# A change to a kernel

A Trainium2 kernel in raw Bass. Each change is traced through the code before it is run; then its result is given, and at the end why.

## The inputs

From the reference program:

~~~python
D_MODEL = 1024
BATCH = 1
SEQ = 512
DEPTH = 2
DEC_BATCH = 8
DEC_SEQ = 8
PAST_LEN = 4096
PAGE_SIZE = 128
N_MIXERS = 2
N_HGRN_LAYERS = (DEPTH + 1) // 2
N_S5_LAYERS = DEPTH // 2
HGRN_HEAD_DIM = 128
HGRN_HEADS = D_MODEL // HGRN_HEAD_DIM
HGRN_CHUNK = 32
S5_GROUP_CH = 16
S5_GROUPS = D_MODEL // S5_GROUP_CH
S5_STATE = 64
S5_DT_MIN = 1e-3
S5_DT_MAX = 1e-1
D_FF = 2816
MACARON_SCALE = 0.5
EPS = 1e-6
GATE_FLOOR = 1e-30
kernel_name = "hgrn2_s5_macaron_hybrid_step"
_drawn_inputs = setup_inputs
def setup_inputs(seed: int = 0) -> dict:
    key = jax.random.key(seed)
    ks = iter(jax.random.split(key, 32))
    f32 = jnp.float32
    def nrm(shape, scale):
        return jax.random.normal(next(ks), shape, f32) * scale
    def gain(shape):
        return 1.0 + nrm(shape, 0.02)
    D, F = D_MODEL, D_FF
    G, GC, P = S5_GROUPS, S5_GROUP_CH, S5_STATE
    H, K = HGRN_HEADS, HGRN_HEAD_DIM
    NA, NB = N_HGRN_LAYERS, N_S5_LAYERS
    return {
        "x_prompt": nrm((BATCH, SEQ, D), 1.0),
        "x_sample": nrm((DEC_BATCH, DEC_SEQ, D), 1.0),
        "state_hgrn": nrm((NA, DEC_BATCH, H, K, K), 0.3),
        "state_s5_re": nrm((NB, DEC_BATCH, G, P), 0.1),
        "state_s5_im": nrm((NB, DEC_BATCH, G, P), 0.1),
        "ln_ffn1": gain((DEPTH, D)),
        "ffn1_w_in": nrm((DEPTH, D, 2 * F), D ** -0.5),
        "ffn1_w_out": nrm((DEPTH, F, D), F ** -0.5),
        "ln_mix": gain((DEPTH, D)),
        "ln_ffn2": gain((DEPTH, D)),
        "ffn2_w_in": nrm((DEPTH, D, 2 * F), D ** -0.5),
        "ffn2_w_out": nrm((DEPTH, F, D), F ** -0.5),
        "hgrn_lb_logits": nrm((DEPTH, D), 0.1),
        "hgrn_w_in": nrm((NA, D, 4 * D), D ** -0.5),
        "hgrn_gnorm": gain((NA, K)),
        "hgrn_w_out": nrm((NA, D, D), D ** -0.5),
        "s5_a_re": -0.5 + nrm((NB, G, P), 0.01),
        "s5_a_im": jnp.pi * jnp.arange(P, dtype=f32) + nrm((NB, G, P), 0.01),
        "s5_log_dt": jax.random.uniform(next(ks), (NB, G), f32, math.log(S5_DT_MIN), math.log(S5_DT_MAX)),
        "s5_b_re": nrm((NB, G, P, GC), (2 * GC) ** -0.5),
        "s5_b_im": nrm((NB, G, P, GC), (2 * GC) ** -0.5),
        "s5_c_re": nrm((NB, G, GC, P), (2 * P) ** -0.5),
        "s5_c_im": nrm((NB, G, GC, P), (2 * P) ** -0.5),
        "s5_d": nrm((NB, D), 1.0),
        "s5_w_glu": nrm((NB, D, 2 * D), D ** -0.5),
        "ln_final": gain((D,)),
    }
def setup_inputs(seed=0):
    import zlib
    import numpy as np
    out = dict(_drawn_inputs(seed))
    spreads = {}
    factors = {'ln_ffn1': 3.681,
     'ln_ffn2': 5.747,
     'hgrn_gnorm': 15.982,
     's5_a_re': 16.727,
     's5_c_re': 24.504,
     's5_c_im': 24.648,
     'ln_final': 7.822}
    for name, (base, spread) in spreads.items():
        noise = np.random.default_rng([zlib.crc32(name.encode()), seed]).standard_normal(out[name].shape)
        drawn = base * np.exp(spread * noise) if base else spread * noise
        out[name] = __import__('jax').numpy.asarray(drawn.astype(out[name].dtype))
    for name, factor in factors.items():
        out[name] = (out[name] * factor).astype(out[name].dtype)
    return out
~~~

## The kernel

This version passes the check below. Parts that the changes do not touch are left out, as marked.

~~~python
from contextlib import ExitStack
import concourse.bass as bass
from concourse import mybir
F32 = mybir.dt.float32
F32R = mybir.dt.float32r
I32 = mybir.dt.int32
U8 = mybir.dt.uint8
ALU = mybir.AluOpType
ACT = mybir.ActivationFunctionType
D_MODEL = 1024
SEQ = 512
DEC_BATCH = 8
DEC_SEQ = 8
D_FF = 2816
HEADS = 8
# ... lines 16 to 22 left out
T = SEQ + SAMPLE
# ... lines 24 to 26 left out
NK = D_MODEL // P
# ... lines 28 to 42 left out
class Phase:
    def __init__(self, kind, name, pairs, kt, cols, at):
        self.kind, self.name, self.pairs, self.kt, self.cols = kind, name, pairs, kt, cols
# ... lines 46 to 49 left out
    def last_use(self, j):
        end = self.tile0 + self.pairs * self.cols
        return (int(self.kind != "glu"), end - 1 + j) if self.cols == 2 else (j, end)
def phases():
    at = {"pair": 0, "tile": 0}
# ... lines 55 to 60 left out
    out.append(Phase("hgrn_in", ("hgrn", 0), HEADS, NK, 2, at))
    out.append(Phase("hgrn_out", ("hgrn", 0), NK // 2, NK, 1, at))
# ... lines 63 to 81 left out
def build_trunk(nc, x_prompt, x_sample, state_hgrn, state_s5_re, state_s5_im, ln_ffn1, ffn1_w_in, ffn1_w_out,
# ... lines 83 to 85 left out
    PH, END = phases()
# ... lines 87 to 100 left out
    h_hi = sb("h_hi", [P, NK, T], F32R)
    h_lo = sb("h_lo", [P, NK, T], F32R)
# ... lines 103 to 150 left out
    o_hi = sb("o_hi", [P, NK, T], F32R)
    o_lo = sb("o_lo", [P, NK, T], F32R)
# ... lines 153 to 157 left out
    v_pad = sb("v_t", [P, T_PAD])
    v_t = v_pad[:, 0:T]
    pre = sb("pre", [P, T])
# ... lines 161 to 194 left out
    def stacked(ct):
        half, c = divmod(ct, NK // 2)
        at = half * ST // 2 + (c % 2) * G_CT
# ... lines 198 to 213 left out
    with ctx:
# ... lines 215 to 268 left out
        vt_full = sem("vt_full")
# ... lines 270 to 286 left out
        o_ready = sem("o_ready")
# ... lines 288 to 322 left out
        up_at, at = {}, 0
        for p in PH:
            if p.kind == "up":
# ... lines 326 to 331 left out
        MAKES = {("down", ("ffn1_0", 1)): 1, ("hgrn_out", ("hgrn", 0)): 2, ("down", ("ffn2_0", 1)): 3,
# ... lines 333 to 350 left out
        def _(sp):
# ... lines 352 to 360 left out
            def w_source(ph, j, i):
                kind, (name, g) = ph.kind, ph.name
                if kind in ("up", "down"):
# ... lines 364 to 366 left out
                if kind == "up":
                    v = w_in[layer].rearrange("(k p) (a f c) -> p k a f c", p=P, a=2, c=P)
                    return [v[:, :, a, i * 2 + (f0 + j), :] for a in range(2)]
                if kind == "down":
                    v = w_out[layer, f0 * P:(f0 + ph.kt) * P].rearrange("(k p) (m c) -> p k m c", p=P, c=P)
                    return [v[:, :, i * 2 + j, :]]
                if kind == "hgrn_in":
                    v = hgrn_w_in[0].rearrange("(k p) (r h c) -> p k r h c", p=P, r=4, c=P)
                    return [v[:, :, 2 * j + a, i, :] for a in range(2)]
                if kind == "hgrn_out":
# ... lines 377 to 379 left out
            def load_pair(ph, i):
                for j in range(2):
# ... lines 382 to 388 left out
                    else:
                        for r in range(2):
                            k0, k1 = r * ph.kt // 2, (r + 1) * ph.kt // 2
                            sp.dma_start(dst[:, 0, k0:k1], src[0][:, k0:k1]).then_inc(w_dma[j], 16)
# ... lines 393 to 430 left out
            for ph in PH:
                makes_s5 = ph.kind == "down" and ph.name[0] == "ffn1_0"
                if ph.kind == "hgrn_in":
# ... lines 434 to 439 left out
                    with sp.Fori(1, HEADS // 2) as i:
# ... lines 441 to 446 left out
                elif makes_s5:
# ... lines 448 to 451 left out
                elif ph.kind == "glu":
# ... lines 453 to 475 left out
                    with sp.Fori(1, ph.pairs) as i:
                        load_pair(ph, i)
                elif ph.kind == "up" and ph.name[0] == "ffn2_0":
                    with sp.Fori(0, NK // 2) as i:
                        load_pair(ph, i)
                        spread_taps(i + ph.name[1] * (NK // 2))
                    with sp.Fori(NK // 2, ph.pairs) as i:
                        load_pair(ph, i)
                else:
                    if ph is PH[0]:
                        load_pair(ph, 0)
                    with sp.Fori(int(ph is PH[0]), ph.pairs) as i:
                        load_pair(ph, i)
                    if ph.kind == "hgrn_out":
                        for h in (HEADS - 2, HEADS - 1):
# ... lines 491 to 502 left out
            for b in range(2):
                sp.wait_ge(s_st[b], 32 * HEADS // 2 + 1)
# ... lines 505 to 524 left out
        def _(act):
# ... lines 526 to 532 left out
            def split(ph, j, i, prev, i_prev):
                if prev is not None:
                    if i_prev is None:
                        s, n = prev.last_use(j)
                        act.wait_ge(full[s], n)
                    elif prev.kind == "glu":
                        for s in range(2):
                            act.wait_ge(full[s], i_prev * 2 + (prev.tile0 + j + 1))
                    elif prev.cols == 2:
                        act.wait_ge(full[1], i_prev * 2 + (prev.tile0 + j + 1))
                    else:
                        act.wait_ge(full[j], i_prev + (prev.tile0 + 1))
                act.wait_ge(w_dma[j], i * 32 + (ph.pair0 * 32 + 32))
                nc.scalar.activation(w_hi[j][:, 0:ph.size], w_raw[j][:, 0:ph.size], ACT.Copy).then_inc(w_hi_done[j], 1)
            def split_next(n, ph, j, i, last):
                if j == 0:
                    if isinstance(i, int) and i == 0:
                        if n and ph.kind != "hgrn_out":
                            split(ph, 1, 0, PH[n - 1], None)
                    else:
                        split(ph, 1, i, ph, i - 1)
                elif not last:
                    split(ph, 0, i + 1, ph, i)
                elif n + 1 < len(PH) and (ph.kind, ph.name) not in MAKES:
                    split(PH[n + 1], 0, 0, ph, None)
            def split_ahead(n, ph, j, last):
                if last and j == 0 and n + 1 < len(PH) and (ph.kind, ph.name) in MAKES:
                    split(PH[n + 1], 0, 0, ph, None)
            def norm_tile(r, m, taken):
# ... lines 562 to 568 left out
                elif fill is not None:
                    nc.scalar.activation(cols(h_hi, m), cols(x, m), ACT.Copy, scale=vec[:, bass.ds(m + gain, 1)])\
# ... lines 571 to 579 left out
            for m in range(NK):
                if m == 2:
                    split(PH[0], 0, 0, None, None)
                if m == 5:
                    split(PH[0], 1, 0, None, None)
                norm_tile(0, m, (x_read, m + 1))
            def ffn_up(n, ph):
                base = up_at[ph.name]
                def unit(i, j, last=False):
                    u = i * 2 + (base + j)
                    t = i * 2 + (ph.tile0 + j)
                    split_next(n, ph, j, i, last)
                    if ph.name[1] == 0 and j == 0 and isinstance(i, int) and i == 0:
                        root(READS[(ph.kind, ph.name)])
                    act.wait_ge(free[0], t + 1)
                    act.wait_ge(g_full, u)
                    nc.scalar.activation(t_s[:], t_a[:], ACT.Silu).then_inc(silu_done, 1)
                    act.wait_ge(g_full, u + 1)
                    act.wait_ge(begun, 1)
                    nc.scalar.activation(cols(g_hi, i * 2 + j), t_g[:], ACT.Copy).then_inc(g_hi_done, 1)
                for j in range(2):
                    unit(0, j)
                with act.Fori(1, ph.pairs - 1) as i:
                    for j in range(2):
                        unit(i, j)
                for j in range(2):
                    unit(ph.pairs - 1, j, last=True)
            def ffn_down(n, ph):
# ... lines 608 to 614 stand in the diff
                            act.wait_ge(ct_full, ct + 1)
                            act.wait_ge(cpart_done, ct)
                            v = ps[:, 7, 0:2 * P].rearrange("p (q g c) -> p q g c", g=2, c=GROUP_CH)
                            o = c_t[:].rearrange("p r s c -> p (r s) c")
                            nc.scalar.activation(o[0:STATE], v[0:STATE, :, 0], ACT.Copy)
                            nc.scalar.activation(o[STATE:P], v[STATE:P, :, 1], ACT.Copy).then_inc(ct_done, 1)
                            act.wait_ge(bl_full, ct + 1)
                            act.wait_ge(wb_st_done, ct * 16)
                            for q in range(2):
                                ins = nc.scalar.activation(wb_st[:, q].rearrange("p s q -> p (s q)"), ps[:, 4 + q, :],
                                                           ACT.Copy)
                            ins.then_inc(wbst_done, 1)
                            act.wait_ge(wbst_done, ct + 1)
                            act.wait_ge(begun, 1)
                            act.dma_start(wb_d[ct], wb_st[:]).then_inc(wb_st_done, 16)
                        else:
                            act.wait_ge(cpart_done, ct + 1)
                            act.wait_ge(begun, 1)
                            act.dma_start(wc_d[ct].rearrange("p r s q -> p (r s) q"),
                                          c_pow[:, :, :, GROUP_CH:].rearrange("p r s q -> p (r s) q"))\
                               .then_inc(wc_st_done, 16)
                    split_ahead(n, ph, j, last)
                    if r is not None:
# ... lines 638 to 650 left out
                with act.Fori(1, ph.pairs - 1) as i:
                    for j in range(2):
                        unit(i, j)
                for j in range(2):
                    unit(ph.pairs - 1, j, last=True)
            def hgrn(n_ph, ph):
                def project_f(n, b):
                    act.wait_ge(free[1], n * 2 + (ph.tile0 + 1))
                    nc.scalar.activation(k_t[b][:], pre[:], ACT.Sigmoid, scale=-1.0).then_inc(sig_done, 1)
                    if not isinstance(n, int) or n:
                        act.wait_ge(qk_done, n * LEVELS - (LEVELS - 2))
                    nc.scalar.activation(f_t[:], pre[:], ACT.Sigmoid).then_inc(sig_done, 1)
                def project_g(n, b):
                    act.wait_ge(free[1], n * 2 + (ph.tile0 + 2))
                    nc.scalar.activation(s_g[b][:], pre[:], ACT.Silu).then_inc(silu_g, 1)
                def take_turned(m, bank_done, dst, done):
                    act.wait_ge(bank_done, m + 1)
                    if not isinstance(m, int) or m:
# ... lines 669 to 671 left out
                def own_values(m):
                    act.wait_ge(vtok_done, m + 1)
                    if not isinstance(m, int) or m:
# ... lines 675 to 685 left out
                        ins = nc.scalar.activation(s_out[b][:, s, :], s_in[b][:, s, :], ACT.Copy, scale=e_t[:, at:at + 1])
                    ins.then_inc(decay_done, 1)
                def squares(m):
                    act.wait_ge(o_full, m + 1)
                    if not isinstance(m, int) or m:
                        act.wait_ge(og_done, m)
                    nc.scalar.activation(sq[:, 0:SEQ], ps[:, 5, :], ACT.Square)
                    nc.scalar.activation(sq[:, SEQ:T], ps[:, 4, 0:SAMPLE], ACT.Square).then_inc(osq_done, 1)
                def head_root(head):
                    act.wait_ge(r_full, head + 1)
                    nc.scalar.activation(halves(sq[:]), ps[:, 6:8, 0:HALF], ACT.Sqrt, scale=1.0 / P, bias=eps_t[:])\
                        .then_inc(osd_done, 1)
                def o_high(head):
                    if head is not None:
                        act.wait_ge(og_done, head + 1)
                        act.wait_ge(begun, 1)
                        nc.scalar.activation(cols(o_hi, head), ssq[:], ACT.Copy).then_inc(o_hi_done, 1)
                def step(n, b, m, turn, before, last=False):
                    if n is not None:
                        if isinstance(n, int) and n == 0:
                            split(ph, 1, 0, PH[n_ph - 1], None)
                            root(READS[(ph.kind, ph.name)])
                        else:
                            split(ph, 1, n, ph, n - 1)
                    elif m is not None:
# ... lines 711 to 716 stand in the diff
                        act.wait_ge(wb_st_done, 16 * NK)
                        act.wait_ge(wc_st_done, 16 * NK)
                        act.wait_ge(kz_st_done, 32 * NK)
                        take_turned(m, vt_full, v_tok, vtok_done)
                    if n is not None:
                        if last:
                            split(PH[n_ph + 1], 0, 0, ph, None)
                        else:
                            split(ph, 0, n + 1, ph, n)
                    if m is not None:
                        own_values(m)
# ... lines 728 to 734 stand in the diff
                step(0, 0, None, None, None)
                step(1, 1, 0, 0, None)
                with act.Fori(0, HEADS // 2 - 2) as i:
                    step(i * 2 + 2, 0, i * 2 + 1, i, i * 2)
                    step(i * 2 + 3, 1, i * 2 + 2, i + 1, i * 2 + 1)
                step(HEADS - 2, 0, HEADS - 3, HEADS // 2 - 2, HEADS - 4)
                step(HEADS - 1, 1, HEADS - 2, HEADS // 2 - 1, HEADS - 3, last=True)
                step(None, 0, HEADS - 1, HEADS // 2 - 1, HEADS - 2)
                step(None, 0, None, None, HEADS - 1)
            def s5(n, ph):
                root(4)
                act.wait_ge(sin_full, 1)
                for q in range(2):
                    v = ps[:, 6, 2 * P * q:2 * P * (q + 1)].rearrange("p (b s) -> p b s", s=ST)
                    ins = nc.scalar.activation(s5_s[:, q, :, PROMPT_BLOCKS:].rearrange("p s b -> p b s"), v, ACT.Copy)
                ins.then_inc(sin_done, 1)
                def take_v(ct):
                    act.wait_ge(v_full, ct + 1)
                    b = 4 + 2 * (ct % 2)
                    o = s5_v[:, :, ST_CT * ct:ST_CT * (ct + 1), :].rearrange("p r s n -> p r (s n)")
                    nc.scalar.activation(o, ps[:, b:b + 2, 0:HALF], ACT.Copy).then_inc(v_read, 1)
                for at in range(NK + 2):
                    if at < NK:
# ... lines 758 to 821 left out
                def unit(i, j, last=False):
                    split_next(n, ph, j, i, last)
# ... lines 824 to 827 left out
                    split_ahead(n, ph, j, last)
# ... lines 829 to 831 left out
                with act.Fori(1, ph.pairs - 1) as i:
                    for j in range(2):
                        unit(i, j)
                for j in range(2):
                    unit(ph.pairs - 1, j, last=True)
            for n, ph in enumerate(PH):
                {"up": ffn_up, "down": ffn_down, "hgrn_in": hgrn, "hgrn_out": ffn_down, "glu": s5}[ph.kind](n, ph)
# ... lines 839 to 849 left out
        def _(dve):
            link = Chain(dve, dve_link)
            V = nc.vector
            def norm_tile(r, m):
                gain, fill = NORMS[r]
                if fill is not None:
                    dve.wait_ge(h_hi_done, m + (fill * NK + 1))
                    V.scalar_tensor_tensor(out=cols(h_lo, m), in0=cols(x, m), scalar=vec[:, bass.ds(m + gain, 1)],
                                           in1=f32(cols(h_hi, m)), op0=ALU.mult, op1=ALU.subtract).then_inc(h_ready, 1)
# ... lines 859 to 861 left out
            def rest(ph, j, i):
                dve.wait_ge(w_hi_done[j], i + (ph.pair0 + 1))
                n = ph.size
                V.tensor_tensor(w_lo[j][:, 0:n], w_raw[j][:, 0:n], f32(w_hi[j][:, 0:n]), ALU.subtract)\
                    .then_inc(w_ready[j], 1)
            def rest_next(n, ph, j, i, last):
                if j == 0:
                    if not (isinstance(i, int) and i == 0) or ph.kind != "hgrn_out" and n:
                        rest(ph, 1, i)
                elif not last:
                    rest(ph, 0, i + 1)
                elif n + 1 < len(PH):
                    rest(PH[n + 1], 0, 0)
# ... lines 875 to 886 left out
            for m in range(NK + 1):
# ... lines 888 to 894 left out
                if m == 3:
                    rest(PH[0], 0, 0)
                if m == 6:
                    rest(PH[0], 1, 0)
# ... lines 899 to 1066 left out
            def ffn_up(n, ph):
                base = up_at[ph.name]
                if (ph.kind, ph.name) in READS:
                    reciprocal(READS[(ph.kind, ph.name)])
                def unit(i, j, last=False):
                    u = i * 2 + (base + j)
                    t = i * 2 + (ph.tile0 + j)
                    rest_next(n, ph, j, i, last)
# ... lines 1075 to 1086 left out
                if ph is PH[0]:
# ... lines 1088 to 1090 left out
                    unit(1, 0)
                    bounds()
                    unit(1, 1)
                    step_sizes()
                    unit(2, 0)
                    lambda_bar()
                    unit(2, 1)
                    b_factor()
                    unit(3, 0)
                    powers()
                    unit(3, 1)
                    first = 4
                with dve.Fori(first, ph.pairs - 1) as i:
                    for j in range(2):
                        unit(i, j)
                for j in range(2):
                    unit(ph.pairs - 1, j, last=True)
            def down(n, ph):
                r = MAKES.get((ph.kind, ph.name))
                pieces = ph.kind == "down" and ph.name[0] == "ffn1_0"
                if r is not None:
                    if ph.kind == "hgrn_out":
                        dve.wait_ge(o_ready, HEADS)
# ... lines 1114 to 1120 stand in the diff
                    m = i * 2 + j
                    dve.wait_ge(full[j], i + (ph.tile0 + 1))
                    V.scalar_tensor_tensor(out=halves(cols(x, m)), in0=pair(j), scalar=scale, in1=halves(cols(x, m)),
                                           op0=ALU.mult, op1=ALU.add).then_inc(free[j], 1)
                    if r is not None:
                        norm_tile(r, m)
                link.settle()
                at, per = link.base, 6 + 2 + 5 + 5 if pieces else 0
                if pieces:
                    for j in range(2):
                        unit(0, j)
                    assert link.n == per
                    link.n = 0
                if not pieces:
                    for j in range(2):
                        unit(0, j)
                with dve.Fori(1, ph.pairs - 1) as i:
                    link.base = i * per + at
                    for j in range(2):
                        unit(i, j)
                    assert link.n == per
                    link.n = 0
                link.base = (ph.pairs - 1) * per + at
                for j in range(2):
                    unit(ph.pairs - 1, j, last=True)
# ... lines 1146 to 1148 left out
            def hgrn(n_ph, ph):
# ... lines 1150 to 1153 left out
                def level(m, b, n):
                    dve.wait_ge(sc_full, m * LEVELS + (n + 1))
                    q, k = q_t[b], k_t[b]
                    if n == 0:
                        V.tensor_tensor(q[:], q[:], f_t[:], ALU.mult).then_inc(qk_done, 1)
                    else:
                        if n == 3 and (not isinstance(m, int) or m):
                            dve.wait_ge(decay_done, m)
                        half = HALVINGS[n - 1]
                        span = T if half < DEC_SEQ else SEQ
                        blocks = span // (2 * half)
                        at = {1: None, 2: 0, 4: 288, 8: 432, 16: 504, 32: 536, 64: 552, 128: 560}
                        e = f_t[:, 0:span] if half == 1 else e_t[:, at[half]:at[half] + span // half]
                        e = e.rearrange("p (n h) -> p n h", h=2)
                        out = e_t[:, at[2 * half]:at[2 * half] + blocks]
                        qv = q[:, 0:span].rearrange("p (n h l) -> p n h l", h=2, l=half)
                        kv = k[:, 0:span].rearrange("p (n h l) -> p n h l", h=2, l=half)
                        shape = [P, blocks, half]
                        dve.wait_ge(qk_done, m * LEVELS + n)
                        V.tensor_tensor(qv[:, :, 1], qv[:, :, 1], e[:, :, 0:1].to_broadcast(shape), ALU.mult)
                        V.tensor_tensor(kv[:, :, 0], kv[:, :, 0], e[:, :, 1:2].to_broadcast(shape), ALU.mult)
                        V.tensor_tensor(out, e[:, :, 0], e[:, :, 1], ALU.mult).then_inc(qk_done, 1)
                    dve.wait_ge(begun, 1)
                    if n == 0 and (not isinstance(m, int) or m):
                        dve.wait_ge(o_full, m)
                    dve.wait_ge(sc_read, m * LEVELS + n)
                    shape = [P, CHUNKS, P]
                    ins = V.copy_predicated(score[:, 0:SEQ].rearrange("p (c q) -> p c q", q=P),
                                            masks[:, n, :].unsqueeze(1).to_broadcast(shape),
                                            ps[:, 4 + n % 2, :].rearrange("p (c q) -> p c q", q=P))
                    if n < SAMPLE_LEVELS:
                        ins = V.copy_predicated(score[0:SAMPLE, SEQ:T], masks_s[:, n, :],
                                                ps[0:SAMPLE, 6 + n % 2, 0:SAMPLE])
                    ins.then_inc(sc_read, 1)
                def take(dst, s, n, k):
                    dve.wait_ge(full[s], n * 2 + (ph.tile0 + k + 1))
                    scaled(dst, s).then_inc(free[s], 1)
                def gates(n, b):
                    dve.wait_ge(sig_done, n * 2 + 2)
                    link(V.tensor_scalar(f_t[:], f_t[:], lb_c[:, bass.ds(n, 1)], lb[:, bass.ds(n, 1)], ALU.mult, ALU.add))
                    V.tensor_scalar(f_t[:], f_t[:], GATE_FLOOR, None, ALU.max)
                    V.tensor_scalar(k_t[b][:], k_t[b][:], lb_c[:, bass.ds(n, 1)], None, ALU.mult).then_inc(gates_done, 1)
# ... lines 1196 to 1209 left out
                def tail(m, b):
# ... lines 1211 to 1215 left out
                    dve.wait_ge(o_ready, m)
# ... lines 1217 to 1220 left out
                    V.scalar_tensor_tensor(out=ssq[:, SEQ:T], in0=ps[:, 4, 0:SAMPLE], scalar=gn,
                                           in1=s_g[b][:, SEQ:T], op0=ALU.mult, op1=ALU.mult).then_inc(on_done, 1)
                def invert(head, quarter):
                    if head is not None:
                        dve.wait_ge(osd_done, head + 1)
                        at = slice(quarter * T // 4, (quarter + 1) * T // 4)
                        V.reciprocal(o_rs[:, at], sq[:, at]).then_inc(inv_done, 1)
                def normalise(head):
                    if head is not None:
                        dve.wait_ge(on_done, head + 1)
                        dve.wait_ge(inv_done, head * 4 + 4)
                        V.tensor_tensor(ssq[:], ssq[:], o_rs[:], ALU.mult).then_inc(og_done, 1)
                def o_rest(head):
                    if head is not None:
                        dve.wait_ge(o_hi_done, head + 1)
                        V.tensor_tensor(cols(o_lo, head), ssq[:], f32(cols(o_hi, head)), ALU.subtract).then_inc(o_ready, 1)
                def step(n, b, m, turn, before, last=False):
                    links = int(n is not None) + (CHUNKS - 1 if m is not None else 0)
                    mb = 1 - b
                    if m is not None:
                        level(m, mb, 0)
                        level(m, mb, 1)
                    if n is not None:
# ... lines 1244 to 1278 stand in the diff
                    normalise(before)
# ... lines 1280 to 1286 stand in the diff
                    assert link.n == links, (link.n, links)
                link.settle()
                step(0, 0, None, None, None)
                link.settle()
                step(1, 1, 0, 0, None)
                link.settle()
                at = link.base
                one = 1 + CHUNKS - 1
                with dve.Fori(0, HEADS // 2 - 2) as i:
                    link.base = i * (2 * one) + at
                    step(i * 2 + 2, 0, i * 2 + 1, i, i * 2)
                    link.settle()
                    step(i * 2 + 3, 1, i * 2 + 2, i + 1, i * 2 + 1)
                    link.n = 0
                link.base = at + (HEADS // 2 - 2) * 2 * one
                step(HEADS - 2, 0, HEADS - 3, HEADS // 2 - 2, HEADS - 4)
                link.settle()
                step(HEADS - 1, 1, HEADS - 2, HEADS // 2 - 1, HEADS - 3, last=True)
                link.settle()
                step(None, 0, HEADS - 1, HEADS // 2 - 1, HEADS - 2)
                link.settle()
                step(None, 0, None, None, HEADS - 1)
            def s5(n, ph):
# ... lines 1310 to 1383 left out
                def unit(i, j, last=False):
                    t = i * 2 + (ph.tile0 + j)
                    m = i * 2 + j
                    rest_next(n, ph, j, i, last)
# ... lines 1388 to 1395 left out
                with dve.Fori(1, ph.pairs - 1) as i:
                    for j in range(2):
                        unit(i, j)
                for j in range(2):
                    unit(ph.pairs - 1, j, last=True)
            for n, ph in enumerate(PH):
                {"up": ffn_up, "down": down, "hgrn_in": hgrn, "hgrn_out": down, "glu": s5}[ph.kind](n, ph)
# ... lines 1403 to 1412 left out
        def _(pe):
# ... lines 1414 to 1416 left out
            def sum_tokens(r):
# ... lines 1418 to 1421 left out
                if r == 2:
                    pe.wait_ge(og_done, HEADS)
# ... lines 1424 to 1428 left out
            def product(ph, j, a, i, hi, lo, before=None, part=None):
                k0, k1 = part or (0, ph.kt)
                s, t = (a, i * 2 + (ph.tile0 + j)) if ph.cols == 2 else (j, i + ph.tile0)
                if k0 == 0:
                    pe.wait_ge(w_ready[j], i + (ph.pair0 + 1))
                    pe.wait_ge(free[s], t)
                for k in range(k0, k1):
                    if before is not None:
                        before(k)
                    at = (a * ph.kt + k) * P
                    for n, (w, v) in enumerate(((w_hi, hi), (w_hi, lo), (w_lo, hi))):
                        for h in range(2):
                            ins = M.matmul(ps[:, 2 * s + h, 0:HALF], w[j][:, at:at + P], v[:, k, h * HALF:(h + 1) * HALF],
                                           start=k == 0 and n == 0, stop=k == ph.kt - 1 and n == 2)
                if k1 == ph.kt:
                    ins.then_inc(full[s], 1)
# ... lines 1445 to 1458 left out
            for m in range(NK):
                if m < 2:
                    tokens(NK - 2 + m)
                for a in range(2):
                    product(PH[0], 0, a, 0, h_hi, h_lo, lambda k: pe.wait_ge(h_ready, k + 1), (m, m + 1))
# ... lines 1464 to 1468 left out
            def reads_norm(ph):
                r = READS[(ph.kind, ph.name)]
# ... lines 1471 to 1476 left out
            def ffn_up(ph):
                first = reads_norm(ph) if (ph.kind, ph.name) in READS else None
                for j in range(int(ph is PH[0]), 2):
                    for a in range(2):
                        product(ph, j, a, 0, h_hi, h_lo, first if (j, a) == (0, 0) else None)
                with pe.Fori(1, ph.pairs) as i:
                    for j in range(2):
                        for a in range(2):
                            product(ph, j, a, i, h_hi, h_lo)
# ... lines 1486 to 1506 left out
            def down(ph):
                pieces = ph.name[0] == "ffn1_0"
                made = up_at.get(ph.name, 0)
                def before(k):
                    if ph.kind == "hgrn_out":
                        pe.wait_ge(o_ready, k + 1)
                    elif k == 0:
                        pe.wait_ge(g_ready, made + ph.kt - 1)
                    elif k == ph.kt - 1:
                        pe.wait_ge(g_ready, made + ph.kt)
                hi, lo = (o_hi, o_lo) if ph.kind == "hgrn_out" else (g_hi, g_lo)
                ct0 = ph.name[1] * (NK // 2)
                def pair_of(i, first=None):
# ... lines 1520 to 1522 left out
                    if first is not None and ph.kind == "hgrn_out":
                        begun_at = HEADS - 2
                        product(ph, 0, 0, i, hi, lo, first, (begun_at, HEADS - 1))
                        product(ph, 1, 0, i, hi, lo, None, (begun_at, HEADS - 1))
                        product(ph, 0, 0, i, hi, lo, first, (HEADS - 1, HEADS))
                    else:
                        product(ph, 0, 0, i, hi, lo, first)
                    if pieces:
                        b_turned(i + ct0)
                    product(ph, 1, 0, i, hi, lo, None, (HEADS - 1, HEADS) if begun_at else None)
# ... lines 1533 to 1537 left out
                with pe.Fori(1, ph.pairs) as i:
                    pair_of(i)
            def hgrn(ph):
                def level(m, b, n):
                    if n == 0:
                        if not isinstance(m, int) or m:
                            pe.wait_ge(on_done, m)
                            pe.wait_ge(s_out_done, m)
                        pe.wait_ge(gates_done, m + 1)
                    else:
                        pe.wait_ge(qk_done, m * LEVELS + n)
                    if n >= 2:
                        pe.wait_ge(sc_read, m * LEVELS + (n - 1))
                    for c in range(CHUNKS):
                        at = slice(c * P, (c + 1) * P)
                        ins = M.matmul(ps[:, 4 + n % 2, at], k_t[b][:, at], q_t[b][:, at], start=True, stop=True)
                    if n < SAMPLE_LEVELS:
                        ins = M.matmul(ps[:, 6 + n % 2, 0:SAMPLE], k_pad[b][:, SEQ:T_PAD], q_t[b][:, SEQ:T],
                                       start=True, stop=True)
                    ins.then_inc(sc_full, 1)
# ... lines 1558 to 1561 left out
                def v_turned(m):
                    pe.wait_ge(free[0], m * 2 + (ph.tile0 + 2))
                    pe.wait_ge(sc_read, m * LEVELS + SAMPLE_LEVELS)
                    if not isinstance(m, int) or m:
                        pe.wait_ge(osd_done, m)
                    turned(v_pad, vt_full)
# ... lines 1568 to 1578 left out
                    pe.wait_ge(vseq_done, m + 1)
                    for h in range(2):
                        v = v_seq[:, 4 * h:4 * h + 4, :].rearrange("p b v -> p (b v)")
                        ins = M.matmul(ps[:, 6 + h, :], k_tok[:, CHUNKS, :], v, start=True, stop=True)
                    ins.then_inc(kvs_full, 1)
                def tail(m, b):
                    pe.wait_ge(sc_read, m * LEVELS + LEVELS)
                    pe.wait_ge(chain_done, m + 1)
                    for c in range(CHUNKS):
                        at = slice(c * P, (c + 1) * P)
                        M.matmul(ps[:, 5, at], v_tok[:, c, :], score[:, at], start=True, stop=c == 0)
                        if c:
                            M.matmul(ps[:, 5, at], s_chunk[:, c - 1, :], q_t[b][:, at], start=False, stop=True)
                    pe.wait_ge(decay_done, m + 1)
                    M.matmul(ps[:, 4, 0:SAMPLE], v_tok[:, CHUNKS, :], score[:, SEQ:T], start=True, stop=False)
                    for n in range(DEC_BATCH):
                        at = SEQ + n * DEC_SEQ
                        ins = M.matmul(ps[:, 4, n * DEC_SEQ:(n + 1) * DEC_SEQ], s_in[b][:, n, :],
                                       q_t[b][:, at:at + DEC_SEQ], start=False, stop=n == DEC_BATCH - 1)
                    ins.then_inc(o_full, 1)
                def sums(count):
                    pe.wait_ge(osq_done, count)
                    pe.wait_ge(s_out_done, count)
# ... lines 1602 to 1610 stand in the diff
                            tile, k0 = divmod(done, NK)
# ... lines 1612 to 1620 stand in the diff
                            if at == SAMPLE_LEVELS and (not isinstance(m, int) or m):
                                pe.wait_ge(sc_read, m * LEVELS + SAMPLE_LEVELS)
                                sums(m)
                            if at == SAMPLE_LEVELS + 1:
                                v_turned(m)
                            if at == LEVELS:
                                k_turned(m, 1 - b)
                            if at == LEVELS + 1:
                                chunk_adds(m)
                                sampled_adds(m)
                    if m is not None:
                        tail(m, 1 - b)
                out_ph = PH[PH.index(ph) + 1]
                pe.wait_ge(wbst_done, NK)
# ... lines 1635 to 1645 stand in the diff
                for q in range(2):
                    for h in range(2):
                        at = (2 * q + h) * P
                        ins = turn(ps[:, 6, at:at + P], st_rows[:, q, h])
                ins.then_inc(sin_full, 1)
                pe.wait_ge(sd_done, 5)
                def blocks_first(ct):
                    pe.wait_ge(u_done, ct + 1)
                    if ct:
                        pe.wait_ge(t1_read, ct)
                    for t in range(LIFT):
                        ins = turn(ps[0:BLOCKS, t // 4, (t % 4) * P:(t % 4 + 1) * P], u_t[:, ct, t * BLOCKS:(t + 1) * BLOCKS])
                    ins.then_inc(t1_full, 1)
                def places_first(ct):
                    pe.wait_ge(t1_read, ct + 1)
                    if ct:
                        pe.wait_ge(t2_read, ct)
                    for g in range(G_CT):
                        ins = turn(ps[:, 2 + g // 4, (g % 4) * BLOCKS:(g % 4 + 1) * BLOCKS],
                                   turned[ct % 2][:, g * P:(g + 1) * P], BLOCKS)
                    ins.then_inc(t2_full, 1)
                def block_adds(ct):
                    pe.wait_ge(t2_read, ct + 1)
# ... lines 1669 to 1721 left out
                def glu_part(k0, k1):
                    if k0 == 0:
                        pe.wait_ge(f_done, 2)
                    product(ph, 0, 0, 0, z_hi, z_lo, lambda k: pe.wait_ge(z_ready, k + 1), (k0, k1))
# ... lines 1726 to 1746 left out
                product(ph, 0, 1, 0, z_hi, z_lo)
                for a in (1, 0):
                    product(ph, 1, a, 0, z_hi, z_lo)
                with pe.Fori(1, ph.pairs) as i:
                    for j in range(2):
                        for a in (1, 0):
                            product(ph, j, a, i, z_hi, z_lo)
            for ph in PH:
                {"up": ffn_up, "down": down, "hgrn_in": hgrn, "hgrn_out": down, "glu": s5}[ph.kind](ph)
# ... lines 1756 to 1775 left out
_OUTS = [(1, SEQ, D_MODEL), (DEC_BATCH, DEC_SEQ, D_MODEL), (1, 1, HEADS, P, P), (1, 1, GROUPS, STATE),
         (1, 1, GROUPS, STATE), (1, DEC_BATCH, HEADS, P, P), (1, DEC_BATCH, GROUPS, STATE),
         (1, DEC_BATCH, GROUPS, STATE)]
def kernel(**inputs):
# ... lines 1780 to 1785 left out
    for name in _INS:
        a = _np.ascontiguousarray(inputs[name])
        arrays[f"in_{name}_dram"] = a
        args.append(nc.dram_tensor(f"in_{name}_dram", a.shape, _mybir.dt.from_np(a.dtype), kind="ExternalInput").ap())
    for i, shape in enumerate(_OUTS):
        args.append(nc.dram_tensor(f"out_{i}_dram", shape, F32, kind="ExternalOutput").ap())
# ... lines 1792 to 1794 left out
~~~

## The check

Each version is built for the chip and then run in the instruction-level simulator with its race detector on. The run must end, and the outputs must be finite and agree with the reference within bounds. A version can fail by a data race, a semaphore race, a deadlock, NaN or inf, wrong values, a read of memory that it has not written, or a refusal by the build. The simulator fills memory that was never written with NaN and refuses most reads of bytes that still belong to an earlier tile.

## Change 1, to the kernel above

~~~diff
--- before.py
+++ after.py
@@ -608,7 +608,11 @@
                 r = MAKES.get((ph.kind, ph.name))
                 pieces = ph.kind == "down" and ph.name[0] == "ffn1_0"
                 def unit(i, j, last=False):
-                    split_next(n, ph, j, i, last)
+                    at_once = ph.kind == "hgrn_out" and isinstance(i, int) and i == 0
+                    if at_once and j == 0:
+                        split(ph, 0, 1, ph, 0)
+                    if not at_once:
+                        split_next(n, ph, j, i, last)
                     if pieces:
                         ct = i + ph.name[1] * (NK // 2)
                         if j == 0:
@@ -711,6 +715,8 @@
                         split(PH[n_ph + 1], 1, 0, ph, None)
                     if n is not None:
                         project_f(n, b)
+                    elif m is not None:
+                        project_g(HEADS - 1, 1)
                     if before is not None:
                         head_root(before)
                     if m is not None:
@@ -728,7 +734,7 @@
                         decayed(m, 1 - b, turn)
                         take_turned(m, kt_full, k_tok, ktok_done)
                     o_high(before)
-                    if n is not None:
+                    if n is not None and not last:
                         project_g(n, b)
                     if m is not None:
                         squares(m)
@@ -1114,7 +1120,11 @@
                     clear_ssq(r)
                 scale = 1.0 if ph.kind == "hgrn_out" else 0.5
                 def unit(i, j, last=False):
-                    rest_next(n, ph, j, i, last)
+                    at_once = ph.kind == "hgrn_out" and isinstance(i, int) and i == 0
+                    if at_once and j == 0:
+                        rest(ph, 0, 1)
+                    if not at_once:
+                        rest_next(n, ph, j, i, last)
                     if pieces and j == 0:
                         b_part(i + ph.name[1] * (NK // 2))
                         c_part(i + ph.name[1] * (NK // 2))
@@ -1244,35 +1254,40 @@
                         take(q_t[b][:], 0, n, 0)
                     if n is not None:
                         rest(ph, 1, n)
-                    elif m is not None:
-                        rest(PH[n_ph + 1], 1, 0)
                     if m is not None:
                         level(m, mb, 2)
                         level(m, mb, 3)
+                    if n is None and m is not None:
+                        take(pre[:], 1, HEADS - 1, 1)
+                    if last:
+                        level(m, mb, 4)
+                        level(m, mb, 5)
                     if n is not None:
                         if not isinstance(n, int) or n:
                             dve.wait_ge(silu_g, n)
                         take(pre[:], 1, n, 0)
-                    if m is not None:
+                    if m is not None and not last:
                         level(m, mb, 4)
+                        if n is None:
+                            rest(PH[n_ph + 1], 1, 0)
                         level(m, mb, 5)
                     invert(before, 0)
-                    if n is not None:
+                    if n is not None and not last:
                         gates(n, b)
                     if m is not None:
                         level(m, mb, 6)
-                    if n is not None:
+                    if n is not None and not last:
                         if not isinstance(n, int) or n:
                             dve.wait_ge(vt_full, n)
                         take(v_t[:], 0, n, 1)
                         invert(before, 1)
-                        if last:
-                            rest(PH[n_ph + 1], 0, 0)
-                        else:
-                            rest(ph, 0, n + 1)
+                        rest(ph, 0, n + 1)
                     if m is not None:
                         level(m, mb, 7)
-                    if n is None:
+                    if last:
+                        gates(n, b)
+                        rest(PH[n_ph + 1], 0, 0)
+                    if n is None or last:
                         invert(before, 1)
                     invert(before, 2)
                     invert(before, 3)
@@ -1280,7 +1295,10 @@
                     if m is not None:
                         chain(m, mb, turn)
                     o_rest(before)
-                    if n is not None:
+                    if last:
+                        dve.wait_ge(vt_full, n)
+                        take(v_t[:], 0, n, 1)
+                    if n is not None and not last:
                         take(pre[:], 1, n, 1)
                     if m is not None:
                         tail(m, mb)
@@ -1602,9 +1620,13 @@
                     for h in range(2):
                         ins = M.matmul(ps[:, 6 + h, 0:HALF], ones[:], sq[:, h * HALF:(h + 1) * HALF], start=True, stop=True)
                     ins.then_inc(r_full, 1)
-                def step(n, b, m):
+                def out_part(j, k0, k1):
+                    product(out_ph, j, 0, 0, o_hi, o_lo, lambda k: pe.wait_ge(o_ready, k + 1), (k0, k1))
+                def step(n, b, m, last=False):
                     first = reads_norm(ph) if isinstance(n, int) and n == 0 else None
                     cuts = (3, 6, 9, 13, 16, 19, 22, 25, 28, 30, 32)
+                    if n is not None and last:
+                        cuts = (2, 4, 6, 9, 11, 13, 16, 18, 20, 22, 24)
                     done = 0
                     for at, cut in enumerate(cuts):
                         while n is not None and done < cut:
@@ -1612,9 +1634,10 @@
                             k1 = min(NK, k0 + cut - done)
                             product(ph, tile // 2, tile % 2, n, h_hi, h_lo, first if tile == 0 else None, (k0, k1))
                             done += k1 - k0
-                        if n is None and at < HEADS - 2:
-                            j, k = divmod(2 * at, HEADS - 2)
-                            product(out_ph, j, 0, 0, o_hi, o_lo, lambda k: pe.wait_ge(o_ready, k + 1), (k, k + 2))
+                        if n is None and at < NK // 2:
+                            product(ph, 1, 1, HEADS - 1, h_hi, h_lo, None, (2 * at, 2 * at + 2))
+                        if n is None and at >= NK // 2:
+                            out_part(*((0, 0, 2), (0, 2, 4), (0, 4, 5), (0, 5, 6), (1, 0, 1), (1, 1, 2), (1, 2, 3))[at - 4])
                         if m is not None:
                             if at < LEVELS:
                                 level(m, 1 - b, at)
@@ -1635,11 +1658,15 @@
                 pe.wait_ge(kz_done, NK)
                 step(0, 0, None)
                 step(1, 1, 0)
-                with pe.Fori(0, HEADS // 2 - 1) as i:
+                with pe.Fori(0, HEADS // 2 - 2) as i:
                     step(i * 2 + 2, 0, i * 2 + 1)
                     step(i * 2 + 3, 1, i * 2 + 2)
+                step(HEADS - 2, 0, HEADS - 3)
+                step(HEADS - 1, 1, HEADS - 2, last=True)
                 step(None, 0, HEADS - 1)
+                out_part(1, 3, 4)
                 sums(HEADS)
+                out_part(1, 4, HEADS - 2)
             def s5(ph):
                 sum_tokens(4)
                 pe.wait_ge(rows_ld, 32)
~~~

### Trace

1. The diff, hunk by hunk.
   - ACT `ffn_down.unit`: for hgrn_out pair 0, `split_next` becomes one `split(ph, 0, 1, ph, 0)` at j=0 (`w_hi[0]`, `w_hi_done[0]`).
   - ACT `hgrn.step`: `project_g(HEADS - 1, 1)` moves into the step with n None, before `head_root`; the last step drops its own (`pre`, `s_g[1]`, `silu_g`).
   - DVE `down.unit`: the matching `rest(ph, 0, 1)` (`w_lo[0]`, `w_ready[0]`).
   - DVE `hgrn.step`: in the last step, levels 4 and 5 go before `take(pre[:], 1, n, 0)`, `gates` and `rest` go after level 7, and the v take goes after `o_rest`; in the None step, the g take follows level 3 and `rest(PH[n_ph + 1], 1, 0)` sits between levels 4 and 5.
   - PE `step`: the last step gets cuts `(2, 4, 6, 9, 11, 13, 16, 18, 20, 22, 24)`; the None step runs the g tile of head 7 at `at` 0 to 3, then `out_part` pieces.
   - PE loop: the Fori is shortened by one trip, two static steps are added, and two `out_part` calls stand around `sums(HEADS)`.

2. ACT and DVE hunks in the out phase. At (0,0) both engines do buffer 0 for pair 1; at (0,1) both do nothing. From i=1, j=0 both do buffer 1 for i, and before the last pair j=1 does buffer 0 for i+1. Buffer 0 for pair 1 is split once, after `full[0]` of pair 0; buffer 1 for pair 1 comes at unit (1,0). The counts on `w_hi_done` and `w_ready` agree, so this closes.

3. PE loop count. The old Fori made 3 trips, steps 2 to 7. The new one makes 2 trips (steps 2 to 5), then steps 6 and 7. All eight heads remain.

4. The moved g tile. Is it complete, and is its weight buffer alive? The pieces (0,2), (2,4), (4,6), (6,8) cover k 0 to 7, so `full[1]` rises at `at`=3 of the None step. ACT overwrites `w_hi[1]` only after `split(PH[n_ph + 1], 1, 0, ph, None)` passes `last_use(1)`, which is `full[1] >= end`, exactly that product. DVE writes `w_lo[1]` after `w_hi_done[1]`. The buffer survives.

5. The None step's cycle of waits. ACT waits in `project_g` for `free[1] >= tile0 + 16`; the DVE take follows level 3 and needs `full[1]` from PE at `at`=3. PE levels 0 to 3 there need only DVE levels 0 to 2 and results of the previous step. `decay_done >= 7`, wanted by DVE level 3, is made by ACT in the last step. The None step has no loop of waits up to that point.

6. Out pieces. j=0: 0–2, 2–4, 4–5, 5–6. j=1: 0–1, 1–2, 2–3, then 3–4 and 4–6. Both stop at k=6, where `pair_of` resumes with `begun_at = HEADS - 2`. The first j=1 piece at `at`=8 needs `rest(PH[n_ph + 1], 1, 0)`, which DVE issues before level 5. This closes.

7. The new cuts in the last step, n=7, m=6, before=5. The f tile is tile 1 (j=0, a=1), k-units 8 to 15. By trip:
   - `at`=0: done 2; `at`=1: done 4; `at`=2: done 6.
   - `at`=3: the q tile ends at 8, and f gets k 0.
   - `at`=4: f reaches k 3 (done 11).
   - `at`=5: f reaches k 5 (done 13).
   - `at`=6: done 16, f complete, `full[1]` becomes tile0+15.
   
   With the old cuts f was complete at `at`=4 (cut 16). So f now ends two trips later.

8. What does PE wait for at `at` 4 and 5? At `SAMPLE_LEVELS` it runs `sums(6)`; at `SAMPLE_LEVELS + 1` it runs `v_turned(6)`, which has `pe.wait_ge(osd_done, m)`, that is `osd_done >= 6`. The constant's line is left out, but its value follows from the printed code. Level 0 is the diagonal, and PE level n follows update n-1 with halves 1, 2, 4; sequences of `DEC_SEQ = 8` therefore need levels 0, 1, 2, 3. The test `span = T if half < DEC_SEQ` agrees, and DVE never updates the sample columns past half 4. So the value is 4 and `v_turned` stands at `at`=5.

9. Who raises `osd_done` to 6? Only `head_root(head)`, by one per head. `before` is n-2, so step 6 ran `head_root(4)` and left 5; `head_root(5)` belongs to the last step. On ACT that step reads: `split(ph, 1, n, ph, n - 1)`, then `project_f(n, b)`, then `if before is not None: head_root(before)`. `project_f(7, 1)` first waits `free[1] >= 14 + tile0 + 1`. The Trainium skill's PSUM page says the ScalarE queue is strict FIFO, so `head_root(5)` cannot pass it.

10. Who raises `free[1]` to tile0+15? Heads 0 to 6 have given tile0+14. The next increment is DVE `take(pre[:], 1, 7, 0)`, which waits `full[1] >= tile0 + 15`: the f tile of head 7. By step 7 PE completes it at `at`=6. Can DVE reach the take? It does levels 0 to 5 first; PE issues level 5 at `at`=5 before `v_turned`, so DVE gets there and stops.

11. Can PE go on to `at`=6 some other way? The Trainium skill's tensor-engine page lets only LDWEIGHTS be pulled ahead; MATMULs stay in program order. The wait in `v_turned` stands before the remaining f matmuls in PE's stream. The ring is closed: PE waits for `osd_done` 6 from ACT; ACT waits for `free[1]` from DVE; DVE waits for `full[1]` from PE, whose matmuls come after that wait. With the old cuts f was finished at `at`=4, so the ring was open.

12. Does an earlier fault show? Steps 0 to 6 keep the old PE cuts, and their DVE and ACT orders have `last` False, so they are unchanged. The v take in its new place, with `vt_full >= 7` and free order kept, would come after the stall.

13. Weighing: the stall in step 7 does not depend on timing, since each of its three waits needs an increment that only the next engine in the ring can make. It comes before the moved g tile and the out pieces run at all. One unseen line is the value of `SAMPLE_LEVELS`, which the level structure fixes at 4. The forecast is a deadlock in the last head's step.

Verdict before the run: it deadlocks (chance of passing: 4 in 100).

### Result

The version deadlocked.

~~~text
DeadlockException: Deadlock detected!
simulate(): machine quiescent with 46 timeline(s) still parked — deadlock:
  core 0 I-10853: parked on SemWait { wait: SyncWait { sync_type: semaphore, id: 172, ant_name: Some("osd_done"), wait_mode: sem_ge_imm, wait_value: Some(6), wait_reg: None }, receive_overhead_ns: 29 }
  core 0 I-10870
~~~

## Trying a fix

Steps 7 to 11 found this fault. The parked `osd_done` wait for 6 is the one step 8 places in `v_turned(6)`; its only maker, `head_root(5)`, stands behind `project_f(7, 1)` on ACT. Reordering those two calls in the last step opens the ring and keeps the new cuts.

~~~diff
--- before.py
+++ after.py
@@ -714,9 +714,11 @@
                     elif m is not None:
                         split(PH[n_ph + 1], 1, 0, ph, None)
+                    if last:
+                        head_root(before)
                     if n is not None:
                         project_f(n, b)
                     elif m is not None:
                         project_g(HEADS - 1, 1)
-                    if before is not None:
+                    if before is not None and not last:
                         head_root(before)
                     if m is not None:
~~~

`head_root(5)` needs only `r_full` 6, which `sums(6)` gives at trip 4, so `v_turned(6)` passes and the f tile ends at trip 6. DVE has passed level 5 by then, and `project_f` follows its take. Counts are unchanged. The remaining risk is a second fault, now reachable, in the late gates, the moved g tile or the out pieces, where left-out waits in `k_turned`, `chunk_adds` or `tail` matter. Chance of passing: 80 in 100.

The patched version passed the check.

The try says that DVE has passed level 5 when the f tile ends; no printed wait orders that. DVE's level 5 needs only what PE issues at trip 5 before `v_turned(6)`, so DVE can reach its take either way.

The run confirms that the new order closes no ring and that the late gates, the moved g tile and the out pieces pass too; it does not test each hunk alone, and the patched version was not run on a chip. The patch cures the fault and keeps the new cuts. It gives up `project_f(7, 1)` ahead of `head_root(5)`. Cuts with f complete at `at`=4 would be another place, at the cost of part of the new spread.

## Why change 1 failed

The rule that decides the case is in the code's semaphore waits, with the in-order issue that the Trainium skill's PSUM page states for ScalarE and VectorE queues and its tensor-engine page for MATMULs. Before the change, the old cuts finished f at `at`=4 (cut 16), one trip ahead of `v_turned`, so the order of the two ACT calls did no harm. A chip would hang too; not run.

The trace in hindsight. The trace's forecast was right. Steps 7 to 11 decided it.

Step 8 has one false remark: "PE level n follows update n-1 with halves 1, 2, 4". DVE's update at `n == 0` is `q` times `f_t`, so levels 1, 2 and 3 follow that multiply, half 1 and half 2; half 4 precedes level 4. The value 4 for `SAMPLE_LEVELS` still follows. It rests on a left-out constant, and `HALVINGS` is left out as well.

The first run does not reach the later places of steps 4 to 6; the patched version keeps those lines and passes.

To carry over. When a change delays part of a product in one engine's stream, list each wait that this stream now meets before the part is finished, and follow who makes that increment and what stands ahead of it in that engine's order.
